# A change to a kernel

A Trainium2 kernel in raw Bass. Each change is traced through the code before it is run; then its result is given, and at the end why.

## The inputs

From the reference program:

~~~python
D_MODEL = 1024
BATCH = 1
SEQ = 512
DEPTH = 4
DEC_BATCH = 8
DEC_SEQ = 1
PAST_LEN = 1024
PAGE_SIZE = 128
N_MIXERS = 3
N_NSA = (DEPTH + 2) // 3
N_GDN = (DEPTH + 1) // 3
N_LRU = DEPTH // 3
NSA_DH = 64
NSA_HEADS = D_MODEL // NSA_DH
NSA_HPG = 4
NSA_KV = NSA_HEADS // NSA_HPG
NSA_Q = NSA_HEADS * NSA_DH
NSA_KVW = NSA_KV * NSA_DH
NSA_IN = NSA_Q + 6 * NSA_KVW + 3 * NSA_HEADS
ROT_DIM = NSA_DH // 4
ROPE_THETA = 500000.0
L_CMP = 32
L_SEL = 64
N_SEL = 16
WINDOW = 512
Q_BLOCK = 128
GDN_DK = 128
GDN_DV = 128
GDN_HEADS = D_MODEL // GDN_DV
GDN_QK = GDN_HEADS * GDN_DK
GDN_VW = GDN_HEADS * GDN_DV
GDN_CONV = 4
GDN_CONV_CH = 2 * GDN_QK + GDN_VW
GDN_IN = GDN_CONV_CH + GDN_VW + 2 * GDN_HEADS
GDN_CHUNK = 64
D_RNN = D_MODEL
LRU_BLOCKS = 8
LRU_BW = D_RNN // LRU_BLOCKS
LRU_CONV = 4
LRU_C = 8.0
D_FF = ((8 * D_MODEL // 3 + 127) // 128) * 128
FFN_CONV = 3
EPS = 1e-6
NEG = -1e30
FORCE = 1e4
kernel_name = 'nsa_gdn_rglru_hybrid_step'
~~~

The reference program's inputs, by name, type and shape:

~~~text
x_prompt: float32 [1, 512, 1024]
x_sample: float32 [8, 1, 1024]
cache_nsa_cmp: float32 [2, 80, 128, 2, 4, 64]
cache_nsa_sel: float32 [2, 80, 128, 2, 4, 64]
state_nsa_win: float32 [2, 8, 512, 2, 4, 64]
state_gdn_S: float32 [1, 8, 8, 128, 128]
state_gdn_conv: float32 [1, 8, 3, 3072]
state_lru_h: float32 [1, 8, 1024]
state_lru_conv: float32 [1, 8, 3, 1024]
state_ffn_conv: float32 [4, 8, 2, 5632]
page_table: int32 [8, 8]
norm_mix_g: float32 [4, 1024]
norm_ffn_g: float32 [4, 1024]
norm_final_g: float32 [1024]
nsa_w_in: float32 [2, 1024, 2608]
nsa_cmp_pe: float32 [2, 2, 32, 64]
nsa_cmp_w: float32 [2, 2, 32, 64, 64]
nsa_w_out: float32 [2, 1024, 1024]
gdn_w_in: float32 [1, 1024, 4112]
gdn_conv_w: float32 [1, 4, 3072]
gdn_A_log: float32 [1, 8]
gdn_dt_bias: float32 [1, 8]
gdn_norm_g: float32 [1, 128]
gdn_w_out: float32 [1, 1024, 1024]
lru_w_in: float32 [1, 1024, 2048]
lru_conv_w: float32 [1, 4, 1024]
lru_conv_b: float32 [1, 1024]
lru_w_ga: float32 [1, 8, 128, 128]
lru_b_ga: float32 [1, 1024]
lru_w_gx: float32 [1, 8, 128, 128]
lru_b_gx: float32 [1, 1024]
lru_lambda: float32 [1, 1024]
lru_w_out: float32 [1, 1024, 1024]
ffn_w_in: float32 [4, 1024, 5632]
ffn_conv_w: float32 [4, 3, 5632]
ffn_w_out: float32 [4, 2816, 1024]
~~~

## The kernel

This version passes the check below. Parts that the changes do not touch are left out, as marked.

~~~python
from contextlib import ExitStack
import concourse.bass as bass
from concourse import mybir
F32 = mybir.dt.float32
F32R = mybir.dt.float32r
BF16 = mybir.dt.bfloat16
I32 = mybir.dt.int32
ACT = mybir.ActivationFunctionType
ALU = mybir.AluOpType
AX = mybir.AxisListType.X
P = 128
D = 1024
# ... lines 13 to 21 left out
CH = 128
NCH = T // CH
HEADS = 16
# ... lines 25 to 27 left out
PCMP = T // 32
CONST_PARTS = [("ident", 128), ("ones", 128), ("neg_upper", 128), ("strict_t", 128), ("same16", 128),
               ("pair16", 128), ("pair32", 128), ("pair64", 128), ("causal", 128), ("rope_swap", 128),
# ... lines 31 to 60 left out
    def ps(self, name, shape, dt=F32):
# ... lines 62 to 67 left out
        self.g, self.ps, self.added = g, ps, added
# ... lines 69 to 133 left out
class Weights:
    def __init__(self, sc, cols, raws, slots, place=None):
        self.raws, self.slots, self.cols = raws, slots, cols
        if place:
            self.raw, self.hi, self.lo = place
        else:
            self.raw = sc.sb("w_raw", [P, raws, cols])
            self.hi = sc.sb("w_hi", [P, slots, cols], F32R)
            self.lo = sc.sb("w_lo", [P, slots, cols], F32R)
# ... lines 143 to 187 left out
    def load(self, sp, u, src, cols=None, parts=None):
# ... lines 189 to 191 left out
        if parts:
            raw = raw[:, 0:cols].rearrange("p (k c) -> p k c", k=parts)
# ... lines 194 to 214 left out
        ps = sc.ps("ps", [P, 2, 512])
# ... lines 216 to 274 left out
        ps = sc.ps("ps", [P, 2, 2, 2, 512])
# ... lines 276 to 508 left out
        self.g, self.ps, self.w, self.first = g, ps, w, first
# ... lines 510 to 529 left out
        mm = three_products(pe, lambda h: self.ps[:, 2 * (m % 3) + h, 0:H], self.w.hi[:, slot, part],
                            self.w.lo[:, slot, part], self.hi[:, kt], self.lo[:, kt], kt == 0, kt == KT - 1)
# ... lines 532 to 584 left out
def lru_stage(nc, d, o, g):
    with ExitStack() as ctx:
# ... lines 587 to 605 left out
        ps = sc.ps("ps", [P, 8, 512])
# ... lines 607 to 715 left out
        def _(dve):
# ... lines 717 to 733 left out
            def recur(n):
                s = n % 2
                bb, decay = root[:, s], a[:, s]
                dve.wait_ge(rooted, n + 1)
                own.did(dve.scalar_tensor_tensor(bb[:, :], decay[:, :], 1.0, bb[:, :], ALU.add, ALU.mult))
# ... lines 739 to 742 left out
                own.did(dve.tensor_tensor_scan(hs[:, n, 0:T], decay[:, 0:T], bb[:, 0:T], 0.0, ALU.mult, ALU.add))
                own.did(dve.tensor_tensor(hs[:, n, T:N], decay[:, T:N], h0[:, n, :], ALU.mult))
# ... lines 745 to 773 left out
GH = 8
GR = 40
def gdn_project(nc, d, o, g, v):
    with ExitStack() as ctx:
# ... lines 778 to 782 left out
        decay = sc.sb("decay", [GH, 1])
# ... lines 784 to 790 left out
        ps = sc.ps("ps", [P, 8, 512])
# ... lines 792 to 808 left out
        spread = sc.sem("spread")
# ... lines 810 to 833 left out
        def _(pe):
# ... lines 835 to 851 left out
            def spread_root(h, t):
# ... lines 853 to 857 left out
                mm.then_inc(spread, 1)
# ... lines 859 to 870 left out
            for c in range(NCH):
                mm = pe.transpose(ps[:, 4, GH * c:GH * c + GH], v.rows[0:GH, c * CH:(c + 1) * CH],
# ... lines 873 to 876 left out
        def _(act):
# ... lines 878 to 881 left out
            for h in range(GH):
                for t in range(3):
# ... lines 884 to 899 left out
                    if h == 0 and t == 1:
# ... lines 901 to 903 left out
                        act.activation(v.rows[32:GR, :].rearrange("p (h n) -> p h n", h=2), ps[32:GR, 6:8, 0:H],
# ... lines 905 to 921 left out
                if h:
                    act.wait_ge(spread, 2 * h)
                act.activation(rs[:, :], ps[:, 6, 0:H], ACT.Sqrt, bias=g.eps[:, 0:1]).then_inc(rooted, 1)
                if h == 0:
                    act.wait_ge(abs_done, 1)
                    act.activation(decay[:, :], heads_w[:, 0:1], ACT.Exp)
                    act.activation(soft[:, 1, :], soft[:, 1, :], ACT.Exp, scale=-1.0).then_inc(exp_done, 1)
        @block.vector
        def _(dve):
            own = Steps(dve, dve_own)
            dve.memset(pre[:, :, 0:3], 0.0)
            dve.memset(v.rows[:, :], 0.0).then_inc(zeroed, 1)
# ... lines 934 to 936 left out
            for i in range(2 * GH):
                k = i if i < GH else 32 + i - GH
                dve.tensor_copy(v.spread[:, i, :], g.ident[:, k:k + 1].to_broadcast([P, P]))
            dve.wait_ge(small_in, 80)
            dve.wait_ge(zeroed, 1)
            def taps(h, t):
                dve.wait_ge(copied, 4 * h + t + 1)
                x, u = pre[:, t, :], conv[:, t, :]
                for j in (2, 1, 0):
                    tap = taps_w[:, h, t, j:j + 1]
                    own.did(dve.scalar_tensor_tensor(u[:, 0:T], x[:, j:j + T], tap, u[:, 0:T], ALU.mult, ALU.add))
                    own.did(dve.scalar_tensor_tensor(u[:, T:N], state[:, h, t, j, :], tap, u[:, T:N],
                                                     ALU.mult, ALU.add))
                    own.settle()
                dve.tensor_copy(last[:, h, t, :], x[:, T:T + 11]).then_inc(convolved, 1)
            def scale(h, t):
                dve.wait_ge(spread, 2 * h + t + 1)
                x = qkv[t][:, h, :].rearrange("p (h n) -> p h n", h=2)
                dve.scalar_tensor_tensor(x, x, CH ** -0.5 if t == 0 else 1.0, ps[:, 6:8, 0:H], ALU.mult,
                                         ALU.mult).then_inc(scaled, 1)
            z, s, out = soft[:, 3, :], soft[:, 2, :], v.rows[0:GH, :]
            terms = [2.0 / k for k in range(17, 0, -2)]
            def grow(c):
                own.did(dve.scalar_tensor_tensor(out, out, c, z, ALU.add, ALU.mult))
                own.settle()
            def soften(h):
                if h == 0:
                    dve.wait_ge(ab_copied, 1)
                    dve.scalar_tensor_tensor(soft[:, 1, :], soft[:, 0, :], -1.0, soft[:, 0, :], ALU.mult,
                                             ALU.max).then_inc(abs_done, 1)
                if h == 1:
                    dve.wait_ge(exp_done, 1)
                    own.did(dve.tensor_scalar(z, soft[:, 1, :], 2.0, None, ALU.add))
                    own.settle()
                    own.did(dve.reciprocal(z, z))
                    own.settle()
                if h == 2:
                    own.did(dve.tensor_tensor(s, soft[:, 1, :], z, ALU.mult))
                    own.settle()
                    own.did(dve.tensor_tensor(z, s, s, ALU.mult))
                    own.settle()
                    own.did(dve.tensor_scalar(out, z, terms[0], None, ALU.mult))
                    own.settle()
                if h == 3:
                    grow(terms[1]), grow(terms[2]), grow(terms[3])
                if h == 4:
                    grow(terms[4]), grow(terms[5]), grow(terms[6])
                if h == 5:
                    grow(terms[7])
                    own.did(dve.scalar_tensor_tensor(out, out, terms[8], s, ALU.add, ALU.mult))
                    own.settle()
                    own.did(dve.scalar_tensor_tensor(soft[:, 1, :], soft[:, 0, :], 0.0, out, ALU.max, ALU.add))
                    own.settle()
                if h == 6:
                    own.did(dve.tensor_scalar(soft[:, 0, :], soft[:, 1, :], decay[:, 0:1], -1.0, ALU.mult, ALU.mult))
                    own.did(dve.memset(soft[:, 2, 0:CH], 1.0))
                    own.settle()
                    for c in range(NCH):
                        sl = slice(c * CH, (c + 1) * CH)
                        dve.tensor_tensor_scan(v.rows[0:GH, sl], soft[:, 2, 0:CH], soft[:, 0, sl], 0.0, ALU.mult, ALU.add)
                    dve.tensor_copy(v.rows[0:GH, T:N], soft[:, 0, T:N]).then_inc(cum_done, 1)
            def rest(at):
                if at + 2 < 4 * GH:
                    w.rest(dve, at + 2)
            for h in range(GH):
                rest(4 * h)
                taps(h, 0)
                rest(4 * h + 1)
                taps(h, 1)
                if h:
                    scale(h - 1, 0)
                rest(4 * h + 2)
                if h:
                    scale(h - 1, 1)
                taps(h, 2)
                rest(4 * h + 3)
                soften(h)
                dve.wait_ge(rooted, h + 1)
                dve.reciprocal(rs[:, :], rs[:, :]).then_inc(inverted, 1)
            scale(GH - 1, 0), scale(GH - 1, 1)
            dve.wait_ge(turned, 1)
# ... lines 1018 to 1031 stand in the diff
                 "full_t", "u", "rhs", "k_left")
        buf = {n: sc.sb(n, [P, 2, 4, CH]) for n in names}
        buf.update({n: sc.sb(n, [P, 2, 4, HALF]) for n in ("power", "power_t", "inv_t", "inv", "part", "mask0", "mask1")})
        packed = {n: sc.sb(f"{n}_packed", [P, HALF]) for n in ("ident", "strict_t", "same16", "pair16", "pair32")}
        state = sc.sb("state", [P, 2, 4, CH])
        ps = sc.ps("ps", [P, 2, 4, 4, CH])
        pe_did = [sc.sem(f"pe_did{x}") for x in range(2)]
        act_did = [sc.sem(f"act_did{x}") for x in range(2)]
        dve_did = [sc.sem(f"dve_did{x}") for x in range(2)]
        cleared = sc.sem("cleared")
        stored = sc.sem("stored")
        block = ctx.enter_context(nc.Block())
        def after(eng, who, x, step, c):
            sem, steps = {"pe": (pe_did, pe_steps), "act": (act_did, act_steps), "dve": (dve_did, dve_steps)}[who]
            if c or step:
                eng.wait_ge(sem[x], c * len(steps) + (steps.index(step) + 1 if step else 0))
        def chunk(t, x, c):
            return t[:, 4 * x:4 * x + 4, c * CH:(c + 1) * CH]
        def wide(col):
            return col.to_broadcast([P, 4, CH])
        def mask(name):
            return packed[name][:, :].rearrange("p (o c) -> p o c", o=1).to_broadcast([P, 4, HALF])
        low, high = slice(0, HALF), slice(HALF, P)
        @block.tensor
        def _(pe):
            pe.wait_ge(cleared, 1)
            def products(x, bank, lhs, rhs):
                for j in range(4):
                    mm = pe.matmul(ps[:, x, bank, j, :], lhs(j), rhs(j), start=True, stop=True)
                mm.then_inc(pe_did[x], 1)
            def turns(x, bank, src):
                for j in range(4):
                    mm = pe.transpose(ps[:, x, bank, j, :], src(j), g.ident)
                mm.then_inc(pe_did[x], 1)
            def half_products(x, bank, lhs, rhs):
                for j in range(4):
                    for half in (low, high):
                        mm = pe.matmul(ps[half, x, bank, j, low], lhs[half, x, j, :], rhs[half, x, j, :],
                                       start=True, stop=True)
                mm.then_inc(pe_did[x], 1)
            def half_turns(x, bank, src, halves):
                for j in range(4):
                    for half in halves:
                        mm = pe.matmul(ps[half, x, bank, j, low], src[half, x, j, low], g.ident[half, half], start=True, stop=True)
                return mm
# ... lines 1077 to 1101 stand in the diff
                            after(pe, "dve", x, "power", c)
                        else:
                            after(pe, "act", x, f"power_t{e - 1}", c)
                        half_products(x, 2, buf["power_t"], buf["power"])
                        if e < 2:
                            half_products(x, 3, buf["power"], buf["power_t"])
                    for x in range(2):
                        after(pe, "act", x, f"power{e}", c)
                        after(pe, "dve", x, "inv_t" if e == 0 else f"grown{e - 1}", c)
                        half_products(x, 1, buf["power"], buf["inv_t"])
                for m in range(2):
                    for x in range(2):
                        after(pe, "dve", x, "masks" if m == 0 else "joined0", c)
                        half_products(x, 2, buf[f"mask{m}"], buf["inv_t"])
                        half_turns(x, 3, buf["inv_t"], (low, high)).then_inc(pe_did[x], 1)
                    for x in range(2):
                        after(pe, "act", x, f"inv{m}", c)
                        half_products(x, 1, buf["inv"], buf["part"])
                for x in range(2):
                    after(pe, "dve", x, "joined1", c)
                    for j in range(4):
                        mm = pe.matmul(ps[low, x, 2, j, low], buf["lower"][high, x, j, high], buf["full_t"][high, x, j, high],
                                       start=True, stop=True)
                    mm.then_inc(pe_did[x], 1)
                    half_turns(x, 3, buf["full_t"], (low,)).then_inc(pe_did[x], 1)
                for x in range(2):
                    after(pe, "act", x, "inv2", c)
                    for j in range(4):
                        mm = pe.matmul(ps[low, x, 1, j, low], buf["inv"][low, x, j, :], buf["part"][low, x, j, :],
# ... lines 1131 to 1136 stand in the diff
                for x in range(2):
                    after(pe, "dve", x, "rhs", c)
                    products(x, 2, lambda j: buf["full_t"][:, x, j, :], lambda j: buf["rhs"][:, x, j, :])
                    turns(x, 0, lambda j: v.k[:, 4 * x + j, cols])
                for x in range(2):
                    after(pe, "act", x, "u", c)
                    for j in range(4):
                        pe.matmul(ps[:, x, 3, j, :], state[:, x, j, :], buf["q_exp"][:, x, j, :], start=True, stop=False)
                        mm = pe.matmul(ps[:, x, 3, j, :], buf["u"][:, x, j, :], buf["attn"][:, x, j, :],
                                       start=False, stop=True)
                    mm.then_inc(pe_did[x], 1)
                    after(pe, "dve", x, "k_left", c)
                    products(x, 1, lambda j: buf["k_left"][:, x, j, :], lambda j: buf["u"][:, x, j, :])
        @block.scalar
        def _(act):
            def run(x, out, src, func=ACT.Copy):
# ... lines 1153 to 1159 stand in the diff
                    after(act, "dve", x, "decay", c)
                    run(x, buf["decay"][:, x], buf["decay"][:, x], ACT.Exp)
                for x in range(2):
                    after(act, "pe", x, "turn_l", c)
                    act.activation(buf["lower"][:, x, :, low], ps[:, x, 0, :, low], ACT.Copy)
                    run(x, buf["lower"][high, x, :, high], ps[high, x, 3, :, high])
                for e in range(3):
                    for x in range(2):
                        after(act, "pe", x, f"square_t{e}" if e < 2 else "square2", c)
                        run(x, buf["power"][:, x], ps[:, x, 2, :, low])
                        if e < 2:
                            run(x, buf["power_t"][:, x], ps[:, x, 3, :, low])
                for m in range(3):
                    for x in range(2):
                        after(act, "pe", x, f"pair{m}", c)
                        rows = low if m == 2 else slice(0, P)
                        run(x, buf["part"][rows, x], ps[rows, x, 2, :, low])
                        after(act, "pe", x, f"turn{m}", c)
                        run(x, buf["inv"][rows, x], ps[rows, x, 3, :, low])
                for x in range(2):
                    after(act, "pe", x, "turn_v", c)
                    run(x, buf["rhs"][:, x], ps[:, x, 0])
# ... lines 1182 to 1187 stand in the diff
                dve.tensor_tensor(out, a, b, op).then_inc(dve_did[x], 1)
            for name, t in packed.items():
                for half in (low, high):
                    dve.tensor_copy(t[half, :], const(g, name)[half, half])
            dve.memset(buf["full_t"][:].rearrange("p x j c -> p (x j c)"), 0.0)
            dve.memset(state[:], 0.0).then_inc(cleared, 1)
            dve.wait_ge(cleared, 1)
# ... lines 1195 to 1202 stand in the diff
                        ins = dve.scalar_tensor_tensor(buf["decay"][:, x, j, :], ps[:, x, 0, j, :], at,
# ... lines 1204 to 1220 stand in the diff
                    after(dve, "dve", x, "strict", c)
                    dve.scalar_tensor_tensor(buf["power_t"][:, x], buf["lower_t"][:, x, :, low], -1.0, mask("same16"),
                                             ALU.mult, ALU.mult).then_inc(dve_did[x], 1)
                for x in range(2):
# ... lines 1225 to 1240 stand in the diff
                for x in range(2):
                    after(dve, "pe", x, "join1", c)
                    dve.tensor_tensor(buf["full_t"][high, x, :, high], buf["inv_t"][high, x], ps[high, x, 1, :, low], ALU.subtract)
                    tt(x, buf["full_t"][low, x, :, low], buf["inv_t"][low, x], ps[low, x, 1, :, low], ALU.subtract)
                for x in range(2):
                    after(dve, "pe", x, "join2", c)
                    dve.tensor_scalar(buf["full_t"][low, x, :, high], ps[low, x, 1, :, low], -1.0, None, ALU.mult).then_inc(dve_did[x], 1)
                for x in range(2):
                    after(dve, "act", x, "v_tok", c)
                    after(dve, "pe", x, "k_state", c)
                    tt(x, buf["rhs"][:, x], buf["rhs"][:, x], ps[:, x, 1], ALU.subtract)
                for x in range(2):
                    after(dve, "pe", x, "turn_k", c)
# ... lines 1254 to 1260 stand in the diff
                    after(dve, "dve", x, "decay_s", c)
                    tt(x, state[:, x], state[:, x], ps[:, x, 1], ALU.add)
        @block.sync
        def _(sp):
            for x in range(2):
                after(sp, "dve", x, None, NCH)
            sp.dma_start(o["gdn_state_p"], state[:]).then_inc(stored, 16)
            sp.wait_ge(stored, 16)
SQ = 16
def gdn_samples(nc, d, o, g, v):
    with ExitStack() as ctx:
        sc = Scope(nc, ctx, "gdns")
        pairs = GH * B
        state = sc.sb("state", [P, pairs, P])
        kq = sc.sb("kq", [P, pairs, 2])
        qk = sc.sb("qk", [P, pairs])
        eg, beta, u, t1, t2, dot = [sc.sb(n, [P, pairs]) for n in ("exp_g", "beta", "u", "t1", "t2", "dot")]
        k_t = sc.sb("k_t", [P, P])
        u_t = sc.sb("u_t", [pairs, P])
        spread_u = sc.sb("spread_u", [P, 2, SQ, P])
        ps = sc.ps("ps", [P, 8, 512])
        zeroed = sc.sem("zeroed")
        states_in = [sc.sem(f"states_in{k}") for k in range(4)]
        packed = sc.sem("packed")
        spread = sc.sem("spread")
        read = sc.sem("read")
        applied = sc.sem("applied")
        act_done = sc.sem("act_done")
        solved = sc.sem("solved")
        turned = sc.sem("turned")
        turned_copied = sc.sem("turned_copied")
        masked = sc.sem("masked")
        outer = sc.sem("outer")
        updated = sc.sem("updated")
        dve_own = sc.sem("dve_own")
        stored = sc.sem("stored")
        block = ctx.enter_context(nc.Block())
        def cols(t):
            return t[:, :, T:N]
        def by_head(t):
            return t.rearrange("p (h b) -> p h b", b=B)
        @block.sync
        def _(sp):
            for k in range(4):
                sl = slice(k * SQ, (k + 1) * SQ)
                sp.dma_start(state[:, sl], d["gdn_state"][:, sl]).then_inc(states_in[k], 16)
            for k in range(4):
                sp.wait_ge(updated, k + 1)
                sp.dma_start(o["gdn_state_s"][:, k * SQ:(k + 1) * SQ, :], state[:, k * SQ:(k + 1) * SQ, :]).then_inc(stored, 16)
            sp.wait_ge(stored, 64)
        @block.gpsimd
        def _(pool):
            pool.memset(k_t[pairs:, :], 0.0)
            pool.memset(spread_u[pairs:].rearrange("p a b c -> p (a b c)"), 0.0).then_inc(zeroed, 1)
        @block.tensor
        def _(pe):
            for h in range(GH):
                pe.matmul(ps[:, 0, B * h:B * h + B], v.spread[:, h, :], v.rows[:, T:N], start=True, stop=True)
            for h in range(GH):
                mm = pe.matmul(ps[:, 1, B * h:B * h + B], v.spread[:, GH + h, :], v.rows[:, T:N], start=True, stop=True)
            mm.then_inc(spread, 1)
            pe.wait_ge(packed, 2)
            pe.matmul(ps[:, 2, 0:pairs], g.ones, qk[:, :], start=True, stop=True).then_inc(spread, 1)
            pe.transpose(ps[0:pairs, 3, 0:P], kq[:, :, 0], g.ident).then_inc(turned, 1)
            for i in range(pairs):
                if i % SQ == 0:
                    pe.wait_ge(states_in[i // SQ], 16)
                mm = pe.matmul(ps[:, 4, 2 * i:2 * i + 2], state[:, i, :], kq[:, i, :], start=True, stop=True)
            mm.then_inc(applied, 1)
            pe.wait_ge(solved, 1)
            pe.transpose(ps[0:pairs, 5, 0:P], u[:, :], g.ident).then_inc(turned, 1)
            pe.wait_ge(zeroed, 1)
            for k in range(4):
                pe.wait_ge(masked, k + 1)
                pe.wait_ge(turned_copied, 2)
                if k:
                    pe.wait_ge(updated, k)
                for n in range(4):
                    mm = pe.matmul(ps[:, n, :], k_t[:, :],
                                   spread_u[:, k % 2, 4 * n:4 * n + 4, :].rearrange("p a c -> p (a c)"),
# ... lines 1341 to 1343 left out
        def _(act):
            act.wait_ge(spread, 1)
# ... lines 1346 to 1352 left out
        def _(dve):
            own = Steps(dve, dve_own)
            dve.tensor_copy(kq[:, :, 0].rearrange("p (h b) -> p h b", b=B), cols(v.k))
            dve.tensor_copy(kq[:, :, 1].rearrange("p (h b) -> p h b", b=B), cols(v.q)).then_inc(packed, 1)
            dve.tensor_tensor(by_head(qk[:, :]), cols(v.k), cols(v.q), ALU.mult).then_inc(packed, 1)
            dve.wait_ge(act_done, 1)
            dve.wait_ge(spread, 2)
# ... lines 1360 to 1364 left out
            own.did(dve.tensor_tensor(by_head(t1[:, :]), cols(v.v), by_head(t1[:, :]), ALU.subtract))
# ... lines 1366 to 1370 left out
            own.did(dve.tensor_tensor(cols(v.y), by_head(dot[:, :]), by_head(t2[:, :]), ALU.add))
            dve.wait_ge(turned_copied, 2)
            def spread_rows(k):
# ... lines 1374 to 1376 left out
                rows = u_t[:, :].rearrange("p (o c) -> p o c", o=1).to_broadcast([pairs, SQ, P])
                dve.tensor_tensor(spread_u[0:pairs, k % 2], rows, at, ALU.mult).then_inc(masked, 1)
# ... lines 1379 to 1389 left out
def gdn_out(nc, d, o, g, v):
    with ExitStack() as ctx:
        sc = Scope(nc, ctx, "gdno")
        ps = sc.ps("ps", [P, 8, 512])
# ... lines 1394 to 1398 left out
        rows = sc.sb("rows", [P, N])
# ... lines 1400 to 1404 left out
        spread = sc.sem("spread")
# ... lines 1406 to 1412 left out
        def _(pe):
# ... lines 1414 to 1421 left out
            for h in range(GH):
                if h >= 3:
                    pe.wait_ge(scaled, h - 2)
                for u in range(2):
                    mm = pe.matmul(ps[:, 2 + 2 * (h % 3) + u, 0:H], v.spread[:, h, :], rows[:, u * H:(u + 1) * H],
                                   start=True, stop=True)
                mm.then_inc(spread, 1)
# ... lines 1429 to 1431 left out
        def _(act):
# ... lines 1433 to 1440 left out
            act.activation(rows[0:GH, :].rearrange("p (h n) -> p h n", h=2), ps[0:GH, 0:2, 0:H], ACT.Sqrt,
# ... lines 1442 to 1448 left out
        def _(dve):
            own = Steps(dve, dve_own)
            flat_rows = to_row[:].rearrange("p a b -> p (a b)")
            dve.memset(rows[:, :], 0.0).then_inc(made, 1)
# ... lines 1453 to 1457 left out
            dve.reciprocal(rows[0:GH, :], rows[0:GH, :]).then_inc(inverted, 1)
            for h in range(GH):
                dve.wait_ge(spread, h + 1)
# ... lines 1461 to 1471 left out
def gdn_stage(nc, d, o, g):
    with ExitStack() as ctx:
# ... lines 1474 to 1476 left out
        v.rows = sc.sb("rows", [P, N])
        v.cum_tok = sc.sb("cum_tok", [P, NCH, GH])
        v.spread = sc.sb("spread", [P, 2 * GH, P])
# ... lines 1480 to 1489 left out
VC = 280
def sample_queries(dve, out, q):
    for gp in range(2):
        rows = out[:, gp, :].rearrange("p (h x) -> p h x", h=2)[:, :, 0:P].rearrange("p h (l c) -> p h l c", c=32)
        for g2 in range(2):
            half = slice(64 * g2, 64 * g2 + 64)
            at = 8 * gp + 4 * g2
            ins = dve.tensor_copy(rows[half, :, :, at:at + 4],
# ... lines 1498 to 1518 left out
def nsa_base(nc, d, o, g, v, layer, j):
# ... lines 1520 to 1527 left out
    with ExitStack() as ctx:
# ... lines 1529 to 1538 left out
        ps = sc.ps("ps", [P, 8, 512])
# ... lines 1540 to 1557 left out
        v_tok = late(4 * P).rearrange("p (h n) -> p h n", h=2)
# ... lines 1559 to 1665 left out
        def _(pe):
            made = 0
            def compress_to(limit):
                nonlocal made
                for x in range(made, limit):
# ... lines 1671 to 1674 left out
                    elif l == 0:
# ... lines 1676 to 1678 left out
                    cols = 64 if n else 40
                    for kv in range(2):
                        for g2 in range(2):
                            rows = slice(64 * g2, 64 * g2 + 64)
                            to = 64 * (g2 if kv == 0 else 1 - g2)
                            mm = pe.matmul(ps[to:to + 64, 6 + g2, 0:cols], w_cmp[rows, kv, l, :], views[rows, kv, l],
# ... lines 1685 to 1689 left out
            for u in range(2, 16):
# ... lines 1691 to 1693 left out
                for kt in range(KT):
                    cols = slice(kt * P, (kt + 1) * P)
                    mm = three_products(pe, lambda h: ps[:, 2 * (u % 3) + h, 0:H], w.hi[:, u % 2, cols], w.lo[:, u % 2, cols],
# ... lines 1697 to 1703 left out
            def v_step(p, kt):
# ... lines 1705 to 1709 left out
                cols = slice(k * VC, (k + 1) * VC)
                w_hi, w_lo = w.hi[:, u % 2, cols], w.lo[:, u % 2, cols]
                for tt in range(5):
                    if kt == 0:
                        pe.wait_ge(*((copied, 16) if p == 0 else (v_copied, tt + 1)))
                    at = kt * N + tt * P
                    x = slice(at, at + P)
                    out = ps[:, tt, 0:VC]
# ... lines 1718 to 1775 left out
            def s_values():
# ... lines 1777 to 1779 left out
                for bh in range(2):
                    mm = pe.matmul(ps[:, 6, 0:256], prob_t[:, bh, :], v_tok[:, bh, :], start=(bh == 0), stop=(bh == 1))
# ... lines 1782 to 1810 left out
        def _(act):
# ... lines 1812 to 1853 left out
            def v_copies(p):
# ... lines 1855 to 1857 left out
                for tt in range(5):
                    rows = slice(0, P if tt < 4 else B)
                    src = ps[rows, tt, 0:VC]
                    if p == 0:
                        act.activation(v.vtn[rows, tt, VC:512], src[:, 0:512 - VC], ACT.Copy)
                        gates = v.gate[:, tt, :] if tt < 4 else v.gate_new[0:B, :]
                        ins = act.activation(gates, src[:, 512 - VC:VC], ACT.Sigmoid)
                    else:
                        ins = act.activation(v.vtn[rows, tt, 0:VC], src, ACT.Copy)
# ... lines 1867 to 1894 left out
            act.activation(v_tok[:, :, :].rearrange("p h (a g n) -> p (h a) g n", a=2, g=2),
# ... lines 1896 to 1906 left out
        def _(dve):
# ... lines 1908 to 1948 left out
            rows = g.ident.rearrange("p (l h c) -> p l h c", h=2, c=16)
            own.did(dve.tensor_reduce(by_sample(v.mine[:, :]), rows, AX, ALU.add))
# ... lines 1951 to 1959 left out
            mask = g.cmp_mask.rearrange("p (i o c) -> p i o c", o=1, c=PCMP).to_broadcast([P, NCH, HEADS, PCMP])
            w.rest(dve, 18)
            for m in range(2):
                dve.wait_ge(c_token, m + 1)
                dve.tensor_tensor(pc[:, 2 * m:2 * m + 2], ps[:, 5, :].rearrange("p (i h c) -> p i h c", i=2, c=PCMP),
                                  mask[:, 2 * m:2 * m + 2], ALU.add).then_inc(c_masked, 1)
# ... lines 1966 to 2031 left out
def nsa_attend(nc, d, o, g, v, j):
# ... lines 2033 to 2035 left out
    with ExitStack() as ctx:
# ... lines 2037 to 2055 left out
        ps = sc.ps("ps", [P, 8, 512])
# ... lines 2057 to 2086 left out
        def sample_rows(y):
            rows = ps[:, 7, 0:P].rearrange("p (l h a g j) -> p h g a j l", l=4, h=2, a=2, g=2)
            for h in range(2):
                for g2 in range(2):
                    half = slice(64 * g2, 64 * g2 + 64)
                    yield (half, y[half, :, T + 4 * h:T + 4 * h + 4].rearrange("p (a j) l -> p a j l", a=2),
                           rows[half, h, g2])
# ... lines 2094 to 2315 left out
        def _(dve):
# ... lines 2317 to 2349 left out
            def rest(u):
                i, t = units[u]
                dve.wait_ge(out_hi, u + 1)
                cols = slice(i * P, (i + 1) * P)
                dve.tensor_tensor(y_lo[:, t, cols], ps[:, 6, 0:P], v.y_hi[:, t, cols],
# ... lines 2355 to 2489 left out
def trunk_program(nc, d, o):
    with ExitStack() as ctx:
# ... lines 2492 to 2504 left out
        g.ident, g.ones, g.neg_upper, g.strict_t, g.same16, g.pair16, g.pair32, g.pair64 = [
            const(g, n) for n in ("ident", "ones", "neg_upper", "strict_t", "same16", "pair16", "pair32", "pair64")]
# ... lines 2507 to 2509 left out
        for layer in range(4):
            if layer % 3 == 0:
                nsa_stage(nc, d, o, g, layer)
            elif layer % 3 == 1:
# ... lines 2514 to 2518 left out
def constants():
# ... lines 2520 to 2532 left out
    parts = {
# ... lines 2534 to 2536 left out
        "same16": blocks(16) * 1.0, "pair16": (blocks(32) & ~blocks(16)) * 1.0,
        "pair32": (blocks(64) & ~blocks(32)) * 1.0, "pair64": (~blocks(64)) * 1.0,
# ... lines 2539 to 2562 left out
def weight_tiles(w, cols):
    import numpy as np
    k, m = w.shape
    return np.ascontiguousarray(w.reshape(k // P, P, m // cols, cols).transpose(2, 1, 0, 3))
def lay_out(i):
# ... lines 2568 to 2608 left out
    cols = np.concatenate([order] + [kv0 + 256 * k + np.arange(256) for k in (0, 1, 2, 4)])
    wf = w[:, :, cols].reshape(2, KT, P, 8, 2, P)
# ... lines 2611 to 2686 left out
~~~

## The check

Each version is built for the chip and then run in the instruction-level simulator with its race detector on. The run must end, and the outputs must be finite and agree with the reference within bounds. A version can fail by a data race, a semaphore race, a deadlock, NaN or inf, wrong values, a read of memory that it has not written, or a refusal by the build. The simulator fills memory that was never written with NaN and refuses most reads of bytes that still belong to an earlier tile.

## Change 1, to the kernel above

~~~diff
--- before.py
+++ after.py
@@ -1018,14 +1018,13 @@
             dve.tensor_copy(v.cum_tok[:, :, :], ps[:, 4, 0:NCH * GH].rearrange("p (c h) -> p c h", c=NCH))
 HALF = CH // 2
 def gdn_chunks(nc, d, o, g, v):
-    pe_steps = ["spread_g", "spread_b", "qk", "kk", "turn_l", "square0", "square_t0", "grow0", "square1", "square_t1",
+    pe_steps = ["spread_g", "spread_b", "kk", "turn_l", "qk", "square0", "square_t0", "grow0", "square1", "square_t1",
                 "grow1", "square2", "grow2", "pair0", "turn0", "join0", "pair1", "turn1", "join1", "pair2",
                 "turn2", "join2", "turn_v", "k_state", "solve", "turn_k", "out", "update"]
     act_steps = ["exp_g", "exp_decay", "lower", "power0", "power_t0", "power1", "power_t1", "power2", "paired0", "inv0",
-                 "paired1", "inv1", "paired2", "inv2", "v_tok", "u"]
-    dve_steps = ["k_beta", "v_beta", "decay", "q_exp", "k_exp", "attn", "lower_t", "strict", "power_t", "inv_t",
-                 "power", "grown0", "grown1", "grown2", "masks", "joined0", "joined1", "joined2",
-                 "rhs", "k_left", "store_o", "decay_s", "add_s"]
+                 "paired1", "inv1", "paired2", "inv2", "v_tok", "u", "store_o"]
+    dve_steps = ["k_beta", "decay", "lower_t", "strict", "power_t", "inv_t", "v_beta", "power", "masks", "grown0", "q_exp",
+                 "grown1", "k_exp", "grown2", "attn", "joined0", "joined1", "joined2", "rhs", "k_left", "decay_s", "add_s"]
     with ExitStack() as ctx:
         sc = Scope(nc, ctx, "gdnc")
         names = ("exp_g", "decay", "k_beta", "q_exp", "k_exp", "v_beta", "lower_t", "attn", "lower",
@@ -1077,25 +1076,29 @@
             for c in range(NCH):
                 cols = slice(c * CH, (c + 1) * CH)
                 for x in range(2):
-                    after(pe, "dve", x, None, c)
-                    after(pe, "act", x, None, c)
+                    if c:
+                        after(pe, "dve", x, "k_left", c - 1)
+                        after(pe, "act", x, "u", c - 1)
                     products(x, 0, lambda j: v.spread[:, 4 * x + j, :], lambda j: v.rows[:, cols])
-                    products(x, 1, lambda j: v.spread[:, GH + 4 * x + j, :], lambda j: v.rows[:, cols])
-                for x in range(2):
-                    products(x, 3, lambda j: v.k[:, 4 * x + j, cols], lambda j: v.q[:, 4 * x + j, cols])
+                    products(x, 2, lambda j: v.spread[:, GH + 4 * x + j, :], lambda j: v.rows[:, cols])
                 for x in range(2):
                     after(pe, "dve", x, "k_beta", c)
                     for j in range(4):
-                        pe.matmul(ps[low, x, 2, j, :], v.k[:, 4 * x + j, c * CH:c * CH + HALF], buf["k_beta"][:, x, j, :], start=True, stop=True)
-                        mm = pe.matmul(ps[high, x, 2, j, low], v.k[:, 4 * x + j, c * CH + HALF:(c + 1) * CH], buf["k_beta"][:, x, j, high],
+                        pe.matmul(ps[low, x, 1, j, :], v.k[:, 4 * x + j, c * CH:c * CH + HALF], buf["k_beta"][:, x, j, :], start=True, stop=True)
+                        mm = pe.matmul(ps[high, x, 1, j, low], v.k[:, 4 * x + j, c * CH + HALF:(c + 1) * CH], buf["k_beta"][:, x, j, high],
                                        start=True, stop=True)
                     mm.then_inc(pe_did[x], 1)
                 for x in range(2):
                     after(pe, "dve", x, "strict", c)
+                    if c:
+                        after(pe, "act", x, "store_o", c - 1)
                     half_turns(x, 0, buf["lower_t"], (low, high))
                     for j in range(4):
                         mm = pe.matmul(ps[high, x, 3, j, high], buf["lower_t"][low, x, j, high], g.ident[low, low], start=True, stop=True)
                     mm.then_inc(pe_did[x], 1)
+                for x in range(2):
+                    after(pe, "act", x, "lower", c)
+                    products(x, 0, lambda j: v.k[:, 4 * x + j, cols], lambda j: v.q[:, 4 * x + j, cols])
                 for e in range(3):
                     for x in range(2):
                         if e == 0:
@@ -1131,6 +1134,7 @@
                                        start=True, stop=True)
                     mm.then_inc(pe_did[x], 1)
                 for x in range(2):
+                    after(pe, "dve", x, "attn", c)
                     turns(x, 0, lambda j: buf["v_beta"][:, x, j, :])
                     after(pe, "dve", x, "joined2", c)
                     products(x, 1, lambda j: buf["k_exp"][:, x, j, :], lambda j: state[:, x, j, :])
@@ -1153,7 +1157,8 @@
                 act.activation(out, src, func).then_inc(act_did[x], 1)
             for c in range(NCH):
                 for x in range(2):
-                    after(act, "dve", x, None, c)
+                    if c:
+                        after(act, "dve", x, "decay_s", c - 1)
                     after(act, "pe", x, "spread_g", c)
                     run(x, buf["exp_g"][:, x], ps[:, x, 0], ACT.Exp)
                 for x in range(2):
@@ -1182,6 +1187,9 @@
                 for x in range(2):
                     after(act, "pe", x, "solve", c)
                     run(x, buf["u"][:, x], ps[:, x, 2])
+                for x in range(2):
+                    after(act, "pe", x, "out", c)
+                    run(x, chunk(v.y, x, c), ps[:, x, 3])
         @block.vector
         def _(dve):
             def tt(x, out, a, b, op=ALU.mult):
@@ -1195,8 +1203,7 @@
             for c in range(NCH):
                 for x in range(2):
                     after(dve, "pe", x, "spread_b", c)
-                    tt(x, buf["k_beta"][:, x], chunk(v.k, x, c), ps[:, x, 1])
-                    tt(x, buf["v_beta"][:, x], chunk(v.v, x, c), ps[:, x, 1])
+                    tt(x, buf["k_beta"][:, x], chunk(v.k, x, c), ps[:, x, 2])
                     after(dve, "act", x, "exp_g", c)
                     for j in range(4):
                         at = v.cum_tok[:, c, 4 * x + j:4 * x + j + 1]
@@ -1204,17 +1211,10 @@
                                                        g.neg_upper, ALU.subtract, ALU.add)
                     ins.then_inc(dve_did[x], 1)
                 for x in range(2):
-                    tt(x, buf["q_exp"][:, x], chunk(v.q, x, c), buf["exp_g"][:, x])
-                    after(dve, "dve", x, "k_beta", c)
-                    tt(x, buf["k_exp"][:, x], buf["k_beta"][:, x], buf["exp_g"][:, x])
-                for x in range(2):
                     after(dve, "act", x, "exp_decay", c)
-                    after(dve, "pe", x, "qk", c)
-                    tt(x, buf["attn"][:, x], ps[:, x, 3], buf["decay"][:, x])
                     after(dve, "pe", x, "kk", c)
-                    dve.tensor_tensor(buf["lower_t"][high, x, :, low], ps[high, x, 2, :, low], buf["decay"][high, x, :, high], ALU.mult)
-                    tt(x, buf["lower_t"][low, x], ps[low, x, 2], buf["decay"][low, x])
-                for x in range(2):
+                    dve.tensor_tensor(buf["lower_t"][high, x, :, low], ps[high, x, 1, :, low], buf["decay"][high, x, :, high], ALU.mult)
+                    tt(x, buf["lower_t"][low, x], ps[low, x, 1], buf["decay"][low, x])
                     after(dve, "dve", x, "lower_t", c)
                     tt(x, buf["lower_t"][:, x, :, low], buf["lower_t"][:, x, :, low], mask("strict_t"))
                 for x in range(2):
@@ -1225,16 +1225,25 @@
                     after(dve, "dve", x, "power_t", c)
                     tt(x, buf["inv_t"][:, x], buf["power_t"][:, x], mask("ident"), ALU.add)
                 for x in range(2):
+                    tt(x, buf["v_beta"][:, x], chunk(v.v, x, c), ps[:, x, 2])
                     after(dve, "act", x, "lower", c)
                     dve.scalar_tensor_tensor(buf["power"][:, x], buf["lower"][:, x, :, low], -1.0, mask("same16"),
                                              ALU.mult, ALU.mult).then_inc(dve_did[x], 1)
+                for x in range(2):
+                    dve.tensor_tensor(buf["mask0"][:, x], buf["lower"][:, x, :, low], mask("pair16"), ALU.mult)
+                    tt(x, buf["mask1"][:, x], buf["lower"][:, x, :, low], mask("pair32"))
                 for e in range(3):
                     for x in range(2):
                         after(dve, "pe", x, f"grow{e}", c)
                         tt(x, buf["inv_t"][:, x], buf["inv_t"][:, x], ps[:, x, 1, :, low], ALU.add)
-                for x in range(2):
-                    dve.tensor_tensor(buf["mask0"][:, x], buf["lower"][:, x, :, low], mask("pair16"), ALU.mult)
-                    tt(x, buf["mask1"][:, x], buf["lower"][:, x, :, low], mask("pair32"))
+                    for x in range(2):
+                        if e == 0:
+                            tt(x, buf["q_exp"][:, x], chunk(v.q, x, c), buf["exp_g"][:, x])
+                        elif e == 1:
+                            tt(x, buf["k_exp"][:, x], buf["k_beta"][:, x], buf["exp_g"][:, x])
+                        else:
+                            after(dve, "pe", x, "qk", c)
+                            tt(x, buf["attn"][:, x], ps[:, x, 0], buf["decay"][:, x])
                 for x in range(2):
                     after(dve, "pe", x, "join0", c)
                     tt(x, buf["inv_t"][:, x], buf["inv_t"][:, x], ps[:, x, 1, :, low], ALU.subtract)
@@ -1254,7 +1263,6 @@
                     tt(x, buf["k_left"][:, x], ps[:, x, 0], wide(buf["decay"][:, x, :, CH - 1:CH]))
                 for x in range(2):
                     after(dve, "pe", x, "out", c)
-                    dve.tensor_copy(chunk(v.y, x, c), ps[:, x, 3]).then_inc(dve_did[x], 1)
                     tt(x, state[:, x], state[:, x], wide(buf["exp_g"][:, x, :, CH - 1:CH]))
                 for x in range(2):
                     after(dve, "pe", x, "update", c)
~~~

### Trace

1. The diff, in order.
 - Step lists: `pe_steps` moves "qk" after "turn_l". `act_steps` gains "store_o". `dve_steps` loses it and is reordered, with "masks" now before "grown0".
 - PE chunk start: the full waits become "k_left" and "u" of c-1. spread_b goes to bank 2 and kk to bank 1. turn_l waits for "store_o" of c-1. qk goes to bank 0 after "lower".
 - PE turn_v: a new wait on "attn".
 - ACT: exp_g waits on "decay_s" of c-1. A new copy of bank 3 into `v.y`.
 - DVE: k_beta and v_beta read bank 2. v_beta, q_exp, k_exp, attn and the masks move. The copy into `v.y` goes.

2. Do the lists match the increments? DVE per x: k_beta 1, decay 2, lower_t 3, strict 4, power_t 5, inv_t 6, v_beta 7, power 8, masks 9, grown0 10, q_exp 11, grown1 12, k_exp 13, grown2 14, attn 15, joined0 to joined2 16 to 18, rhs 19, k_left 20, decay_s 21, add_s 22. The list has 22 names in that order. The first tensor op of the mask pair carries no increment, so masks counts once. PE has 28: spread_g 1, spread_b 2, kk 3, turn_l 4, qk 5, square0 6 and so on, up to update 28. ACT has 17, with u 16 and store_o 17. The counts agree, and the final sync wait of NCH * 22 is reachable.

3. Does the chunk start overwrite live PSUM? `ps` is [P,2,4,4,CH] in fp32, so one (x, bank) is 4*128*4 = 2048 bytes, one physical bank. For c=1, PE waits for DVE 20 and ACT 16. Bank 0 last held turn_k, read by k_left (20). Bank 2 last held solve, read by u (16). Both readers are finished. For c=0 there is no earlier reader within the loop. The last chunk repeats the same relation with larger offsets.

4. Can kk overwrite bank 1 before add_s of c-1 reads it? kk waits for `after(pe, "dve", x, "k_beta", c)`, which at c=1 is 22+1 = 23. The add_s increment is 22 on the same DVE queue, so it precedes. This wait also orders PE's later read of `state` in k_state behind add_s.

5. Bank 2 holds spread_b until v_beta, now a late read. square0 writes bank 2 after `after(pe, "dve", x, "power", c)`, value 8 in chunk 0, and v_beta is 7. Closed by that wait. The square_t0 write into bank 3 is behind ACT's "lower" too, since DVE waits for "lower" before power.

6. Bank 0 sequence: spread_g is read by exp_g and decay. turn_l waits for strict (4), beyond decay (2), and decay waited for exp_g. ACT then reads turn_l with two activations, the second incrementing "lower". qk waits for "lower", attn reads qk, and turn_v waits for "attn". No gap there. Bank 3: out of c-1 is read by ACT's store_o, and turn_l of c waits for 17*(c-1)+17. The ACT copy from PSUM fp32 to SBUF is a legal access by the Trainium skill's page on PSUM.

7. Could the SBUF buffers be overwritten early? exp_g of c waits for decay_s of c-1 (21), which follows q_exp, k_exp and its own column read on DVE. q_exp and attn of c follow DVE's wait on "out" of c-1. k_exp and v_beta of c follow the wait on "k_state", whose PE step comes after turn_v. The moved k_exp lost its own wait on k_beta. The wait on lower_t (3) in the same chunk already covers k_beta (1), so the read after write on DVE has a semaphore.

8. The move of "masks" changes what every wait on that name covers. The unchanged PE lines are:
 `after(pe, "dve", x, "masks" if m == 0 else "joined0", c)`
 `half_products(x, 2, buf[f"mask{m}"], buf["inv_t"])`
 `half_turns(x, 3, buf["inv_t"], (low, high))`.
 In the old list masks came after grown2, so the wait also covered the last update of `inv_t`. In the new list masks is 9 and grown2 is 14. Does some other wait supply 14 before pair0?

9. Chunk 0, x=0, on PE: grow2 waits for ACT power2 and for DVE grown1 (12), then increments at its last matmul. grow2 for x=1 follows, then pair0 for x=0 waits for DVE at least 9. PE has already seen 12, so this wait holds nothing. pair0 streams `inv_t[half, 0, j, :]` at once, and turn0 reads it as the stationary operand.

10. Meanwhile DVE, after `after(dve, "pe", x, "grow2", c)`, runs `tt(x, buf["inv_t"][:, x], buf["inv_t"][:, x], ps[:, x, 1, :, low], ALU.add)`. It reads and writes the same `inv_t` bytes. It may start only when grow2 is complete, exactly when PE is free to run pair0. Could ACT order them? PE's last ACT wait before pair0 is power2, and power2 waits only for square2. That chain does not contain grown2. Nothing orders the DVE write against the PE read.

11. Does the same hole occur in other trips? In the middle chunk c=1, masks is 31, grown1 34 and grown2 36, so PE passes on 31 having seen 34. The last chunk has the same distances. For x=1 the relation is identical. At m=1 the wait is joined0 (16), which covers 14, so of PE's reads of `inv_t` only pair0 and turn0 are exposed. The Trainium skill's overview states that engines run in parallel and that unsynchronised access to one memory is a hazard.

12. Is there a further fault in bank 1? join0 writes bank 1 while grown2 reads grow2's result from it. join0 waits for `after(pe, "act", x, "inv0", c)`, which depends on turn0 and not on grown2. So this pair is unordered too, in PSUM, and follows from the same missing cover.

13. Weighing. Counts, bank swaps, the ACT store and the reuse of buffers are all closed. The wait on "masks" fails to reach grown2 in every chunk, from the first one on, while `inv_t` is written by DVE and read by PE. Wrong inverses could follow if PE reads old bytes, but the unordered pair comes first and stands on any schedule. No deadlock appears, since every wait names an earlier reachable count. The forecast is a data race on `inv_t` in chunk 0.

Verdict before the run: it fails with a data race (chance of passing: 3 in 100).

### Result

The version failed with a data race.

~~~text
RaceCondition: Single-core race (core 0)
WRITE(gdnc_inv_t_sb) without proper synchronization with prior op READ(gdnc_inv_t_sb) which is PE instruction #8835, but this WRITE is only synchronized with PE instructions through #8826.
Prior Instruction I-16076 :  PE Matmult wait:S[gdnc_dve_did0]>=9 out=[dt.float32@gdnc_ps_set+1024:[[4096, 64], [1, 64]]] in=[dt.float32@gdnc_inv_t_sb_set:[[512, 64], [1, 64]], dt.float32@gdnc_mask0_sb_set:[[512, 64], [1, 64]]] start_tensor_calc=True stop_tensor_calc=True tile_size=(64, 64) tile_position=(0, 0) 
Current Instruction I-17877 : DVE TensorTensor wait:S[gdnc_pe_did0]>=13 out=[dt.float32@gdnc_inv_t_sb_set:[[512, 128], [1, 256]]] in=[dt.float32@gdnc_inv_t_sb_set:[[512, 128], [1, 256]], dt.float32@gdnc_ps_set+512:[[4096, 128], [128, 4], [1, 64]]] op=AluOpType.add  update:S[gdnc_dve_did0]++1
~~~

## Trying a fix

Steps 8 to 10 found this. The message's PE Matmult, waiting for 9 ("masks"), is pair0 reading `inv_t` beside `mask0`; its DVE add, waiting for 13 ("grow2"), is grown2. The first wait for `half_products` must reach 14, "grown2", which also covers the masks.

~~~diff
--- before.py
+++ after.py
@@ -1115,5 +1115,5 @@
                 for m in range(2):
                     for x in range(2):
-                        after(pe, "dve", x, "masks" if m == 0 else "joined0", c)
+                        after(pe, "dve", x, "grown2" if m == 0 else "joined0", c)
                         half_products(x, 2, buf[f"mask{m}"], buf["inv_t"])
                         half_turns(x, 3, buf["inv_t"], (low, high)).then_inc(pe_did[x], 1)
~~~

pair0 and turn0 now start after count 14, so they read the finished `inv_t`; join0 follows them on PE, which closes bank 1 as well. No count changes. grown2 needs only grow2, already issued before pair0, so no cycle arises. The remaining risk is the last ACT copy into `v.y`, which only the end of the block orders; `v.cum_tok` appears to rely on that too. A pass is likely. Chance of passing: 90 in 100.

The patched version passed the check.

The pass confirms that waiting for 14 ends the conflict on `inv_t` in the simulator; the patched version was not run on a chip. It cures the fault. pair0 gives up its overlap with grown2, which was the race, and the new step order stays whole. The run does not single out the forecast's point on bank 1, though the code bears it out. No other printed wait names "masks".

## Why change 1 failed

Within one chunk and one x, an `after` wait covers its named step and those earlier in that engine's list, and nothing later; this rule comes from the code. Before the change "masks" stood after "grown2", so one wait covered both, and pair0 was protected by that position alone.

On a chip the harm would be real: the Trainium skill's overview says engines run in parallel and unsynchronised access to one memory is a hazard, so pair0 and turn0 could use an unfinished inverse.

The trace in hindsight. Steps 8 to 10 decided it, with the counts of step 11 for the second chunk; these counts hold when recounted.

Step 10 is false in "exactly when PE is free to run pair0": after grow2 of x=0, PE still runs grow2 of x=1, as step 9 itself says. The unordered pair is unaffected.

The pass supports the closings of steps 2 to 7 in the simulator only.

To carry over. When the order of a list that turns names into semaphore counts changes, recount every wait on a name in it and list what the old count covered and the new one does not, whether a step moved earlier or later. Here "masks" had silently stood for the last update of `inv_t` before pair0.
